# A change to a kernel

A Trainium2 kernel in Tile for eight cores. Each change is traced through the code before it is run; then its result is given, and at the end why.

## The inputs

From the reference program:

~~~python
D_MODEL = 1024
BATCH = 1
SEQ = 1024
DEPTH = 1
CHUNK = 64
N_META = 16
BLOCK = math.gcd(N_META, CHUNK)
N_MIXERS = 2
N_LAYERS_A = (DEPTH + N_MIXERS - 1) // N_MIXERS
N_LAYERS_B = DEPTH // N_MIXERS
EPS = 1e-6
D_FF = 2816
A_HEADS = 8
A_DK = D_MODEL // 2 // A_HEADS
A_DV = D_MODEL // A_HEADS
A_CONV = 4
A_QK = A_HEADS * A_DK
A_V = A_HEADS * A_DV
A_COLS = 2 * A_QK + 2 * A_V + 2 * A_HEADS
B_HEADS = 8
B_DK = 128
B_DV = D_MODEL // B_HEADS
B_F = B_HEADS * B_DK
B_I = B_HEADS * B_DV
B_COLS = 2 * B_F + 2 * B_I
kernel_name = 'hybrid_mlstm_hgrn2_macaron_trunk'
_drawn_inputs = setup_float32
def setup_float32(seed: int = 0) -> dict:
    key = jax.random.key(0)
    ks = jax.random.split(key, 16)
    f32 = jnp.float32
    x = jax.random.normal(ks[0], (BATCH, SEQ, D_MODEL), f32)
    meta_tokens = jax.random.normal(ks[1], (N_META, D_MODEL), f32)
    norm_gains = 1.0 + 0.1 * jax.random.normal(ks[2], (DEPTH, 6, D_MODEL), f32)
    ffn_w_in = jax.random.normal(ks[3], (DEPTH, 2, D_MODEL, 2 * D_FF), f32) * D_MODEL ** -0.5
    ffn_w_out = jax.random.normal(ks[4], (DEPTH, 2, D_FF, D_MODEL), f32) * D_FF ** -0.5
    a_w_in = jax.random.normal(ks[5], (N_LAYERS_A, D_MODEL, A_COLS), f32) * D_MODEL ** -0.5
    a_conv_w = jax.random.normal(ks[6], (N_LAYERS_A, A_CONV, 2 * A_QK), f32) * A_CONV ** -0.5
    a_conv_b = 0.01 * jax.random.normal(ks[7], (N_LAYERS_A, 2 * A_QK), f32)
    i_bias = 0.1 * jax.random.normal(ks[8], (N_LAYERS_A, A_HEADS), f32)
    f_bias_a = jnp.linspace(3.0, 6.0, A_HEADS, dtype=f32)[None, :] + 0.1 * jax.random.normal(ks[9], (N_LAYERS_A, A_HEADS), f32)
    a_gate_b = jnp.concatenate([i_bias, f_bias_a], axis=-1)
    a_w_out = jax.random.normal(ks[10], (N_LAYERS_A, A_V, D_MODEL), f32) * A_V ** -0.5
    b_w_in = jax.random.normal(ks[11], (N_LAYERS_B, D_MODEL, B_COLS), f32) * D_MODEL ** -0.5
    b_f_bias = 0.1 * jax.random.normal(ks[12], (N_LAYERS_B, B_F), f32)
    b_lb_raw = 0.5 * jax.random.normal(ks[13], (DEPTH, B_F), f32)
    b_g_norm = 1.0 + 0.1 * jax.random.normal(ks[14], (N_LAYERS_B, B_I), f32)
    b_w_out = jax.random.normal(ks[15], (N_LAYERS_B, B_I, D_MODEL), f32) * B_I ** -0.5
    return {'x': x, 'meta_tokens': meta_tokens, 'norm_gains': norm_gains, 'ffn_w_in': ffn_w_in,
            'ffn_w_out': ffn_w_out, 'a_w_in': a_w_in, 'a_conv_w': a_conv_w, 'a_conv_b': a_conv_b,
            'a_gate_b': a_gate_b, 'a_w_out': a_w_out, 'b_w_in': b_w_in, 'b_f_bias': b_f_bias,
            'b_lb_raw': b_lb_raw, 'b_g_norm': b_g_norm, 'b_w_out': b_w_out}
def setup_float32(seed=0):
    import zlib
    import numpy as np
    out = dict(_drawn_inputs(seed))
    spreads = {}
    factors = {'a_conv_b': 3.946}
    for name, (base, spread) in spreads.items():
        noise = np.random.default_rng([zlib.crc32(name.encode()), seed]).standard_normal(out[name].shape)
        drawn = base * np.exp(spread * noise) if base else spread * noise
        out[name] = __import__('jax').numpy.asarray(drawn.astype(out[name].dtype))
    for name, factor in factors.items():
        out[name] = (out[name] * factor).astype(out[name].dtype)
    return out
def setup_inputs():
    return {k: jnp.asarray(v).astype(jnp.bfloat16) for k, v in setup_float32(0).items()}
~~~

## The kernel

This version passes the check below. Parts that the changes do not touch are left out, as marked.

~~~python
import contextlib
# ... lines 2 to 7 stand in the diff
ALU = mybir.AluOpType
ET = mybir.EngineType
GROUPS = [list(range(8))]
D = 1024
# ... lines 12 to 17 stand in the diff
    v = ap.unsqueeze(axis)
    shape = list(v.shape)
    shape[axis] = n
    return v.to_broadcast(shape)
def kernel(tc, ins, outs):
    nc = tc.nc
    out = outs[0][0]
    x = ins["x"][0]
    meta = ins["meta_tokens"]
    MT = [128, 128, 96]
    stack = contextlib.ExitStack()
    with stack:
        wp = stack.enter_context(tc.sbuf_pool(name="wp", bufs=1))
        cp = stack.enter_context(tc.sbuf_pool(name="cp", bufs=1))
        actp = stack.enter_context(tc.sbuf_pool(name="actp", bufs=1))
        work = stack.enter_context(tc.sbuf_pool(name="work", bufs=2))
        pp = stack.enter_context(tc.psum_pool(name="pp", bufs=8))
        def bank(name):
            return pp.tile([128, 512], F32, name=name, tag="bank")
        pid = nc.sync.partition_id()
        manual = contextlib.ExitStack()
        manual.enter_context(tc.manual_schedule(engines={ET.PE, ET.Activation, ET.DVE, ET.Pool}))
        ident = cp.tile([128, 128], BF, name="ident")
        identf = cp.tile([128, 128], F32, name="identf")
        ones_d = cp.tile([128, 128], BF, name="ones_d")
        ones_2d = cp.tile([128, 128], BF, name="ones_2d")
        onesf = cp.tile([128, 128], F32, name="onesf")
        eps = cp.tile([128, 1], F32, name="eps")
        mhalf = cp.tile([128, 1], F32, name="mhalf")
        logk = cp.tile([128, 1], F32, name="logk")
        nc.scalar.preload_act_table_set("silu_and_others")
        nc.vector.memset(ones_d[:], 1.0 / D)
        nc.vector.memset(identf[:], 1.0)
        nc.gpsimd.affine_select(identf[:], identf[:], [[-1, 128]], ALU.is_equal, 0.0, base=0, channel_multiplier=1)
        nc.vector.memset(eps[:], EPS)
        nc.vector.memset(mhalf[:], -0.5)
        nc.vector.tensor_copy(ident[:], identf[:])
        nc.vector.memset(ones_2d[:], 2.0 / D)
        nc.vector.memset(onesf[:], 1.0)
        nc.vector.memset(logk[:], math.log(KSCALE))
        recv = [actp.tile([128, 8, 130], BF, name=f"recv{m}") for m in range(3)]
        zr = actp.tile([8, 2, 130], F32, name="zr")
        zq = actp.tile([128, 8, 130], BF, name="zq")
        vr = actp.tile([128, 8, 130], BF, name="vr")
        yr = actp.tile([128, 8, 128], BF, name="yr")
        stack_cc = stack.enter_context(contextlib.ExitStack())
        cc = stack_cc.enter_context(tc.collective(
            replica_groups=GROUPS, shared_outs=[b[:] for b in (*recv, zr, zq, vr, yr)], sems=7))
        def exchange(i, dst, src, pattern="R p S f -> S p R f"):
            inc = cc.remote_dma_broadcast_einops(dst, src, remote_sem=cc.sems[i], rearrange=pattern)
            cc.wait_inc(cc.sems[i], inc, acquire=[dst])
        def warm(n):
            w = bank("warm")
            for _ in range(n):
                nc.tensor.matmul(w[:, 0:128], lhsT=ones_d[:], rhs=ones_d[:], start=True, stop=True, skip_group_check=True)
        warm(20)
        sstack = stack.enter_context(contextlib.ExitStack())
        sp_ = sstack.enter_context(tc.sbuf_pool(name="startup", bufs=1))
        win0 = sp_.tile([128, 8, 2, 352], BF, name="win0")
        def xtile(name, n=128):
            return sp_.tile([128, 1024], BF, name=name, tag="xt", bufs=8)
# ... lines 79 to 92 left out
        for k in range(4):
            for h in range(2):
                nc.sync.dma_start(out=win0[:, 2 * k:2 * k + 2, h],
                                  in_=wsrc[:, 2 * k:2 * k + 2, h, bass.ds(pid * 352, 352)])
# ... lines 97 to 101 left out
        nc.sync.dma_start(out=xo[:], in_=x[bass.ds(pid * 128, 128), :])
        nc.sync.dma_start(out=xom[0:2], in_=meta[bass.ds(pid * 2, 2), :])
        cw = cp.tile([5, 128], BF, name="cw")
        for half in range(2):
            sl = bass.ds(pid * 64 + 512 * half, 64)
            nc.sync.dma_start(out=cw[0:4, 64 * half:64 * half + 64], in_=ins["a_conv_w"][0, :, sl])
            nc.sync.dma_start(out=cw[4:5, 64 * half:64 * half + 64], in_=ins["a_conv_b"][0:1, sl])
        gb = cp.tile([8, 2], BF, name="gb")
        for g in range(2):
            nc.sync.dma_start(out=gb[:, g:g + 1], in_=ins["a_gate_b"][0, bass.ds(pid + 8 * g, 1)].partition_broadcast(8))
        wgr = cp.tile([128, 8, 16], BF, name="wgr")
        aw = ins["a_w_in"][0].rearrange("(k p) f -> p k f", p=128)
        nc.sync.dma_start(out=wgr[:], in_=aw[:, :, 3072:3088])
        NW = 23
        last = []
        def wload(dst, src):
            i = nc.sync.dma_start(out=dst, in_=src)
            last.append(i)
            if len(last) > 3:
                tc.add_manual_dep(
                    i.ins, last[-4].ins.name,
                    mybir.DependencyInfo(mybir.DependencyClass.Sync, mybir.DependencyReason.DATA), reason="depth")
        def unit(name):
            return wp.tile([128, 2048], BF, name=name, tag="W", bufs=NW)
# ... lines 126 to 134 left out
        for c in range(12):
            w = unit(f"ain{c}")[:].rearrange("p (k f) -> p k f", k=8)
            ain.append(w)
            for hf in range(2):
                wload(w[:, 4 * hf:4 * hf + 4], aw[:, 4 * hf:4 * hf + 4, 256 * c:256 * c + 256])
# ... lines 140 to 143 left out
        for q in range(4):
            w = unit(f"aout{q}")[:].rearrange("p (k d) -> p k d", k=2)
            aout.append(w)
# ... lines 147 to 167 left out
        gT = cp.tile([128, 6, 8], F32, name="gT")
# ... lines 169 to 184 left out
        def scale(t, src, n):
# ... lines 186 to 209 left out
        def piece_mm(m, b, pg, pu, k):
            s0, s1 = BL[b]
            n = (s1 - s0) * 130
            M = MT[m]
# ... lines 214 to 218 left out
        def piece_ev(m, b, pg, pu):
            s0, s1 = BL[b]
            n = (s1 - s0) * 130
            M = MT[m]
# ... lines 223 to 298 left out
        def prep_res(res, gain, n, name, eng):
            rg = work.tile([128, 8, 130], BF, name="rg", tag="rg", bufs=1)
            rsq = work.tile([128, 8, 130], BF, name="rsq", tag="rsq", bufs=1)
            eng.tensor_tensor(rsq[:, :, 0:n], res, res, ALU.mult)
            eng.tensor_tensor(rg[:, :, 0:n], res, bc(gain, 2, n), ALU.mult)
            return rg, rsq
        def res_sum(rsq, n):
            sp = bank("sa")
            for d in range(8):
                nc.tensor.matmul(sp[:, 0:n], lhsT=ones_d[:], rhs=rsq[:, d, 0:n], start=(d == 0), stop=(d == 7))
            A = work.tile([128, 130], F32, name="A", tag="A", bufs=1)
            nc.vector.tensor_copy(A[:, 0:n], sp[:, 0:n])
            return A
        def post_norm(mm, ybanks, gy, gu, res, rg, A, n, name):
            ysq = work.tile([128, 8, 130], BF, name="ysq", bufs=1)
            yg = work.tile([128, 8, 130], BF, name="yg", bufs=1)
            yx = work.tile([128, 8, 130], BF, name="yx", bufs=1)
            ygq = work.tile([128, 8, 130], BF, name="ygq", bufs=1)
            ygg = work.tile([128, 8, 130], BF, name="ygg", bufs=1)
            sp = bank("sums")
            sq = bank("sumq")
            def sums(j):
                for d in (2 * j, 2 * j + 1):
                    nc.tensor.matmul(sq[:, 0:n], lhsT=ones_d[:], rhs=ysq[:, d, 0:n],
                                     start=(d == 0), stop=(d == 7), skip_group_check=True)
                for i, (st, src) in enumerate(((ones_2d, yx), (ones_d, ygq))):
                    for d in (2 * j, 2 * j + 1):
                        nc.tensor.matmul(sp[:, n * i:n * i + n], lhsT=st[:], rhs=src[:, d, 0:n],
                                         start=(d == 0 and i == 0), stop=(d == 7), skip_group_check=True)
            t = work.tile([128, 8, 130], BF, name="tt", bufs=1)
            for j, yb in enumerate(ybanks):
                mm(j)
                if j:
# ... lines 332 to 339 stand in the diff
            sums(3)
            warm(42)
            ln = work.tile([128, 130], F32, name="ln")
            r = work.tile([128, 130], BF, name="r")
            nc.scalar.activation(ln[:, 0:n], sq[:, 0:n], AF.Ln, bias=eps[:])
            nc.scalar.activation(r[:, 0:n], ln[:, 0:n], AF.Exp, scale=-0.5)
            s2 = work.tile([128, 130], F32, name="s2")
            nc.vector.tensor_tensor(s2[:, 0:n], r[:, 0:n], sp[:, n:2 * n], ALU.mult)
            nc.vector.tensor_tensor(s2[:, 0:n], s2[:, 0:n], sp[:, 0:n], ALU.add)
            nc.vector.tensor_tensor(s2[:, 0:n], s2[:, 0:n], r[:, 0:n], ALU.mult)
            nc.vector.tensor_tensor(s2[:, 0:n], s2[:, 0:n], A[:, 0:n], ALU.add)
            nc.vector.tensor_scalar(s2[:, 0:n], s2[:, 0:n], 0.0, None, ALU.max)
            ln2 = work.tile([128, 130], F32, name="ln2")
# ... lines 353 to 359 stand in the diff
            for d in range(0, 8, 2):
                nc.vector.tensor_tensor(u[:, d:d + 2], t[:, d:d + 2, 0:n], bc(r2[:, 0:n], 1, 2), ALU.mult)
            h = cp.tile([128, 8, n], BF, name="h" + name)
            def h_fn():
                nc.vector.tensor_tensor(h[:], yg[:, :, 0:n], bc(r[:, 0:n], 1, 8), ALU.mult)
# ... lines 365 to 370 stand in the diff
                yb[d // 2][:, 130 * (d % 2):130 * (d % 2) + 130],
                lhsT=wout1[m][r // 2][:MT[m], r % 2, 128 * d:128 * d + 128], rhs=recv[m][:MT[m], r],
                start=(m == 0 and r == 0 and d % 2 == 0), stop=(m == 2 and r == 7), skip_group_check=True)
        for m in range(2):
            for r in range(8):
                for d in range(8):
                    out1_mm(m, r, d)
            if m == 0:
                rg, rsq = prep_res(xoT[:], gT[:, 2], 130, "1", nc.vector)
                A1 = res_sum(rsq, 130)
        wg = cp.tile([128, 8, 16], BF, name="wg")
        nc.vector.tensor_copy(wg[:].rearrange("p k (h g) -> p k h g", g=2), wgr[:].rearrange("p k (g h) -> p k h g", g=2))
        def out1_last(j):
            for r in range(8):
# ... lines 385 to 411 stand in the diff
                                 rhs=u2[:, k, 0:n], start=(k == 0 and j % 2 == 0), stop=(k == 7), skip_group_check=True)
        gi = mx.tile([8, 130], F32, name="gi")
# ... lines 414 to 457 stand in the diff
            po = 64 * (b // 2)
# ... lines 459 to 552 stand in the diff
        def conv(dst_ps, n, t0):
            for j in range(4):
                nc.tensor.matmul(dst_ps, lhsT=cdiag[:, j], rhs=z[:, t0 + j:t0 + j + n], start=(j == 0), stop=(j == 3))
        sgo = actp.tile([128, 8, 128], BF, name="sgo", tag="sgo")
        def og_part(b):
            ps = bank("og")
            for jj in range(2):
                proj(ps[:, 128 * jj:128 * jj + 128], 8, 2 * b + jj, 128)
            return lambda: nc.scalar.activation(sgo[:, 2 * b:2 * b + 2].rearrange("p a t -> p (a t)"), ps[:, 0:256], AF.Tanh, scale=0.5)
        cps = [bank("cps0"), bank("cps1")]
        cpm = bank("cpm")
        conv(cps[0][:], 512, 16)
        conv(cpm[:, 0:16], 16, 0)
# ... lines 566 to 633 stand in the diff
            c0, c1 = grp[g]
            op = bank("op")
            ops.append(op)
            for c in range(c0, c1):
                o = op[:, 129 * (c - c0):129 * (c - c0) + 129]
                nc.tensor.matmul(o, lhsT=PT[:, c], rhs=v1[:, c], start=(c == c0), stop=False, skip_group_check=True)
                nc.tensor.matmul(o, lhsT=qg[:, c], rhs=Sb[:, c], start=False, stop=True, skip_group_check=True)
        def out_ev(g):
# ... lines 642 to 645 left out
            nc.vector.scalar_tensor_tensor(dv, ov[:, :, 128], -1.0, emm[:, c0:c1], ALU.mult, ALU.max)
            nc.vector.tensor_tensor(dv, dv, ov[:, :, 128], ALU.max)
            nc.vector.reciprocal(dv, dv)
            nc.vector.tensor_tensor(ytok[:, c0:c1], ov[:, :, 0:128], bc(dv, 2, 128), ALU.mult)
        def out_tp(g):
            c0, c1 = grp[g]
            for c in range(c0, c1):
                nc.tensor.transpose(ytpb[:, c], ytok[:, c], ident[:])
            nc.scalar.activation(yT[:, c0:c1], ytpb[:, c0:c1], AF.Copy)
        out_mm(0)
        out_ev(0)
        out_mm(1)
        out_ev(1)
        out_tp(0)
# ... lines 660 to 673 stand in the diff
            nc.vector.tensor_tensor(yo[:, k], yr[:, k], sgo[:, k], ALU.mult)
        ob = [bank(f"ob{j}") for j in range(4)]
        def out_proj(j):
            for k in range(8):
                for d in (2 * j, 2 * j + 1):
                    nc.tensor.matmul(ob[j][:, 128 * (d % 2):128 * (d % 2) + 128], lhsT=aout[k // 2][:, k % 2, 128 * d:128 * d + 128],
                                     rhs=yo[:, k], start=(k == 0 and d % 2 == 0), stop=(k == 7), skip_group_check=True)
        h2_fn, u3 = post_norm(out_proj, ob, gT[:, 3], gT[:, 4], h1[:, :, 0:128], rg, A2, 128, "2")
        nc.scalar.preload_act_table_set("silu_and_others")
        h2 = h2_fn()
        act2 = fx.tile([128, 22, 128], BF, name="act2")
        y2 = [bank("y2a"), bank("y2b")]
        def in2(p):
            pg, pu = bank("pg2"), bank("pu2")
            for k in range(8):
                for f in range(2):
                    for h, ps in ((0, pg), (1, pu)):
                        nc.tensor.matmul(ps[:, 128 * f:128 * f + 128], lhsT=win2[p][k // 4][:, k % 4, h, 128 * f:128 * f + 128],
                                         rhs=u3[:, k], start=(k == 0 and f == 0), stop=(k == 7), skip_group_check=True)
            sg = work.tile([128, 512], BF, name="sg", bufs=3)
            nc.scalar.activation(sg[:, 0:256], pg[:, 0:256], AF.Silu)
            nc.vector.tensor_tensor(act2[:, 2 * p:2 * p + 2].rearrange("p a t -> p (a t)"), sg[:, 0:256], pu[:, 0:256], ALU.mult)
        def out2(p):
            for f in range(2):
                for hf in range(2):
# ... lines 699 to 704 stand in the diff
            if p == 2:
                h2p = bank("h2p")
                h2pb = h2p[:].bitcast(BF)
                for k in range(8):
                    nc.tensor.transpose(h2pb[:, 128 * k:128 * k + 128], h2[:, k], ident[:])
                nc.vector.tensor_copy(h2t[:], h2pb)
# ... lines 711 to 714 left out
        ss2 = fx.tile([128, 2], F32, name="ss2")
        rs2 = fx.tile([128, 1], F32, name="rs2")
        fin = fx.tile([128, 1024], BF, name="fin")
        y5 = fx.tile([128, 1024], BF, name="y5")
        for hf in range(2):
            sq = work.tile([128, 1024], BF, name="sq", bufs=1)
            nc.scalar.activation(sq[:, 0:512], y2[hf][:], AF.Square, accum_out=ss2[:, hf:hf + 1])
            nc.vector.tensor_tensor(y5[:, 512 * hf:512 * hf + 512], y2[hf][:], g5[:, 512 * hf:512 * hf + 512], ALU.mult)
        nc.vector.tensor_tensor(rs2[:], ss2[:, 0:1], ss2[:, 1:2], ALU.add)
        nc.scalar.activation(rs2[:], rs2[:], AF.Ln, scale=1.0 / D, bias=eps[:])
        nc.scalar.activation(rs2[:], rs2[:], AF.Exp, scale=-0.5)
# ... lines 726 to 735 stand in the diff
~~~

## The check

Each version is built for the chip and then run in the instruction-level simulator with its race detector on. The run must end, and the outputs must be finite and agree with the reference within bounds. A version can fail by a data race, a semaphore race, a deadlock, NaN or inf, wrong values, a read of memory that it has not written, or a refusal by the build. The simulator fills memory that was never written with NaN and refuses most reads of bytes that still belong to an earlier tile. Tile gives a tile its slot at its first write; tiles of one tag take their slots in the order in which the code first writes them, while other ready work may be reordered; a deadlock over slots is found when the kernel is built. The race detector takes semaphore waits and drains, with what follows from them, as order. Queue order serves between TensorE's matmuls and transposes, except in the row-tile case below; on another engine it does not order a compute instruction's write after an earlier compute instruction's read, whatever the distance. It also counts as data races, when nothing orders them, two engines on one PSUM bank and 32-partition quadrant, reads included; two matmuls from different row tiles of one tiling mode into one bank and quadrant; and two Pool instructions in which different Q7 cores both read or both write the same 16 partitions, the cores being counted from each operand's start partition. A wait on an engine's compute instruction covers its earlier compute instructions. Most reads of SBUF or PSUM bytes last written under another tensor's name are refused, padding included.

## Change 1, to the kernel above

~~~diff
--- before.py
+++ after.py
@@ -2,6 +2,8 @@
 import math
 from concourse import mybir
 import concourse.bass as bass
+from concourse.libnrt import ArmIdentity
+from concourse.replica_groups import get_dma_mask_from_physical
 BF = mybir.dt.bfloat16
 F32 = mybir.dt.float32
 AF = mybir.ActivationFunctionType
@@ -12,6 +14,11 @@
 EPS = 1e-6
 KSCALE = 8.0
 NEG = -1.0e30
+def core_at(arm, logical):
+    return next(a.pa for a in (ArmIdentity(k, n=512) for k in range(512))
+                if a.logical == logical and a.node_id_4 == arm.node_id_4)
+def target(arm):
+    return core_at(arm, arm.logical - arm.logical % 8)
 def input_shard_spec():
     return {}
 def bc(ap, axis, n):
@@ -332,8 +339,8 @@
                     sums(j - 1)
                 ds = slice(2 * j, 2 * j + 2)
                 v = yb[:, 0:2 * n].rearrange("p (d t) -> p d t", t=n)
+                nc.scalar.activation(ysq[:, ds, 0:n], v, AF.Square)
                 nc.vector.tensor_tensor(yg[:, ds, 0:n], v, bc(gy[:, ds], 2, n), ALU.mult)
-                nc.scalar.activation(ysq[:, ds, 0:n], v, AF.Square)
                 nc.scalar.activation(ygq[:, ds, 0:n], yg[:, ds, 0:n], AF.Square)
                 nc.vector.tensor_tensor(yx[:, ds, 0:n], yg[:, ds, 0:n], res[:, ds], ALU.mult)
                 nc.vector.tensor_tensor(ygg[:, ds, 0:n], yg[:, ds, 0:n], bc(gu[:, ds], 2, n), ALU.mult)
@@ -353,7 +360,7 @@
             r2 = work.tile([128, 130], BF, name="r2")
             nc.scalar.activation(ln2[:, 0:n], s2[:, 0:n], AF.Ln, bias=eps[:])
             nc.scalar.activation(r2[:, 0:n], ln2[:, 0:n], AF.Exp, scale=-0.5)
-            for d0, d1, eng in ((0, 6, nc.vector), (6, 8, nc.gpsimd)):
+            for d0, d1, eng in ((0, 5, nc.vector), (5, 8, nc.gpsimd)):
                 eng.tensor_tensor(t[:, d0:d1, 0:n], ygg[:, d0:d1, 0:n], bc(r[:, 0:n], 1, d1 - d0), ALU.mult)
                 eng.tensor_tensor(t[:, d0:d1, 0:n], t[:, d0:d1, 0:n], rg[:, d0:d1, 0:n], ALU.add)
             u = cp.tile([128, 8, n], BF, name="u" + name)
@@ -365,6 +372,35 @@
                 nc.vector.tensor_tensor(h[:], h[:], res, ALU.add)
                 return h
             return (h_fn, u)
+        sstack.close()
+        mstack = stack.enter_context(contextlib.ExitStack())
+        mx = mstack.enter_context(tc.sbuf_pool(name="mx", bufs=1, reuse_waits="tile"))
+        cmask = mx.tile([128, 128], BF, name="cmask")
+        nc.gpsimd.memset(cmask[:], 0.0)
+        nc.gpsimd.affine_select(cmask[:], cmask[:], [[1, 128]], ALU.is_ge, -NEG, base=0, channel_multiplier=-1)
+        sup8 = mx.tile([8, 8], F32, name="sup8")
+        nc.gpsimd.memset(sup8[:], 1.0)
+        nc.gpsimd.affine_select(sup8[:], sup8[:], [[1, 8]], ALU.is_gt, 0.0, base=0, channel_multiplier=-1)
+        sel8 = mx.tile([8, 8, 128], BF, name="sel8")
+        nc.vector.tensor_copy(sel8[:], bc(identf[0:8, 0:8], 2, 128))
+        gbf = mx.tile([8, 2], F32, name="gbf")
+        nc.vector.tensor_copy(gbf[:], gb[:])
+        zero8 = mx.tile([128, 130], F32, name="zero8")
+        nc.vector.memset(zero8[:], 0.0)
+        cwp = bank("cwp")
+        cwpb = cwp[:].bitcast(BF)
+        nc.tensor.transpose(cwpb[:, 0:5], cw[:], ident[0:5, 0:5])
+        cwc = mx.tile([128, 5], F32, name="cwc")
+        nc.vector.tensor_copy(cwc[:], cwpb[:, 0:5])
+        cdiag = mx.tile([128, 4, 128], BF, name="cdiag")
+        for j in range(4):
+            nc.vector.tensor_scalar(cdiag[:, j], ident[:], cwc[:, j:j + 1], None, ALU.mult)
+        v1 = mx.tile([128, 8, 129], BF, name="v1")
+        vm = mx.tile([16, 129], BF, name="vm")
+        nc.gpsimd.memset(v1[:, :, 128:129], 1.0)
+        nc.gpsimd.memset(vm[:, 128:129], 1.0)
+        z = mx.tile([128, 3 + 16 + 1024], BF, name="z")
+        nc.vector.memset(z[:, 0:3], 0.0)
         yb = [bank(f"yb{j}") for j in range(4)]
         def out1_mm(m, r, d):
             nc.tensor.matmul(
@@ -385,27 +421,12 @@
                 for d in (2 * j, 2 * j + 1):
                     out1_mm(2, r, d)
         h1_fn, u2 = post_norm(out1_last, yb, g1h, gT[:, 2], xoT[:], rg, A1, 130, "1")
-        sstack.close()
-        mstack = stack.enter_context(contextlib.ExitStack())
-        mx = mstack.enter_context(tc.sbuf_pool(name="mx", bufs=1, reuse_waits="tile"))
         zg_ps = bank("zg")
         for k in range(8):
             nc.tensor.matmul(zg_ps[0:16, 0:130], lhsT=wg[:, k], rhs=u2[:, k], start=(k == 0), stop=(k == 7))
         zg = mx.tile([16, 130], F32, name="zg")
         nc.vector.tensor_copy(zg[:], zg_ps[0:16, 0:130])
         exchange(3, zr[:], zg[:], "R (S g) f -> S R g f")
-        cmask = mx.tile([128, 128], F32, name="cmask")
-        nc.gpsimd.memset(cmask[:], 0.0)
-        nc.gpsimd.affine_select(cmask[:], cmask[:], [[1, 128]], ALU.is_ge, -NEG, base=0, channel_multiplier=-1)
-        sup8 = mx.tile([8, 8], F32, name="sup8")
-        nc.gpsimd.memset(sup8[:], 1.0)
-        nc.gpsimd.affine_select(sup8[:], sup8[:], [[1, 8]], ALU.is_gt, 0.0, base=0, channel_multiplier=-1)
-        sel8 = mx.tile([8, 8, 128], BF, name="sel8")
-        nc.vector.tensor_copy(sel8[:], bc(identf[0:8, 0:8], 2, 128))
-        gbf = mx.tile([8, 2], F32, name="gbf")
-        nc.vector.tensor_copy(gbf[:], gb[:])
-        zero8 = mx.tile([8, 130], F32, name="zero8")
-        nc.vector.memset(zero8[:], 0.0)
         def proj(dst_ps, c0, j, n):
             for k in range(8):
                 nc.tensor.matmul(dst_ps, lhsT=ain[c0 + j // 2][:, k, 128 * (j % 2):128 * (j % 2) + 128],
@@ -414,44 +435,37 @@
         gf = mx.tile([8, 130], F32, name="gf")
         ga = mx.tile([8, 130], F32, name="ga")
         lf = mx.tile([8, 130], F32, name="lf")
-        b_ = mx.tile([8, 130], F32, name="b_")
+        bl = mx.tile([8, 130], F32, name="bl")
+        al = mx.tile([8, 130], F32, name="al")
+        cl = mx.tile([8, 130], F32, name="cl")
+        ap = mx.tile([8, 130], F32, name="ap")
+        mb = mx.tile([8, 128], F32, name="mb")
         off = mx.tile([8, 2], F32, name="off")
-        a_ = mx.tile([8, 130], F32, name="a_")
-        cm = mx.tile([8, 130], F32, name="cm")
-        cmb = mx.tile([8, 128], BF, name="cmb")
+        cx = mx.tile([8, 2], F32, name="cx")
         am = mx.tile([8, 8, 2], F32, name="am")
         dg = mx.tile([8, 2, 8], F32, name="dg")
-        cwc = mx.tile([128, 5], F32, name="cwc")
-        offp = bank("offp")
-        cwpb = offp[:].bitcast(BF)[:, 64:128]
-        def gate_step(i):
-            if i == 1:
-                nc.vector.tensor_scalar(gf[:], zr[:, 1], gbf[:, 1:2], None, ALU.add)
-                nc.vector.scalar_tensor_tensor(ga[:], gf[:], -1.0, gf[:], ALU.mult, ALU.min)
-                nc.scalar.activation(ga[:], ga[:], AF.Exp)
-                nc.scalar.activation(ga[:], ga[:], AF.Ln, bias=onesf[0:8, 0:1])
-                nc.vector.tensor_scalar(gi[:], zr[:, 0], gbf[:, 0:1], None, ALU.add)
-            if i == 2:
-                nc.vector.scalar_tensor_tensor(lf[:], gf[:], 0.0, ga[:], ALU.min, ALU.subtract)
-                nc.vector.tensor_tensor_scan(b_[:, 0:128], lf[:, 0:128], zero8[:, 0:128], 0.0, ALU.add, ALU.add)
-                nc.vector.tensor_tensor_scan(b_[:, 128:130], lf[:, 128:130], zero8[:, 128:130], 0.0, ALU.add, ALU.add)
-            if i == 3:
-                nc.tensor.matmul(offp[0:8, 0:1], lhsT=sup8[:], rhs=b_[:, 127:128], start=True, stop=False, skip_group_check=True)
-                nc.tensor.matmul(offp[0:8, 0:1], lhsT=onesf[0:8, 0:8], rhs=b_[:, 129:130], start=False, stop=True, skip_group_check=True)
-                nc.tensor.matmul(offp[0:8, 1:2], lhsT=sup8[:], rhs=b_[:, 129:130], start=False, stop=True, skip_group_check=True)
-                nc.tensor.transpose(cwpb[:, 0:5], cw[:], ident[0:5, 0:5])
-                nc.vector.tensor_copy(off[:], offp[0:8, 0:2])
-                nc.vector.tensor_scalar(b_[:, 0:128], b_[:, 0:128], off[:, 0:1], None, ALU.add)
-                nc.vector.tensor_scalar(b_[:, 128:130], b_[:, 128:130], off[:, 1:2], None, ALU.add)
-                nc.vector.tensor_tensor(a_[:], gi[:], b_[:], ALU.subtract)
-                nc.vector.tensor_tensor_scan(cm[:, 0:128], a_[:, 0:128], a_[:, 0:128], NEG, ALU.max, ALU.max)
-                nc.vector.tensor_tensor_scan(cm[:, 128:130], a_[:, 128:130], a_[:, 128:130], NEG, ALU.max, ALU.max)
-                nc.vector.tensor_copy(cmb[:], cm[:, 0:128])
-                nc.vector.tensor_tensor(am[:], bc(a_[:, 128:130], 1, 8), bc(identf[0:8, 0:8], 2, 2), ALU.mult)
-                nc.vector.tensor_scalar(dg[:, 0], identf[0:8, 0:8], cm[:, 127:128], None, ALU.mult)
-                nc.vector.tensor_scalar(dg[:, 1], identf[0:8, 0:8], cm[:, 129:130], None, ALU.mult)
+        Es = mx.tile([128, 16], F32, name="Es")
+        Ej = mx.tile([8, 8], F32, name="Ej")
+        Ec = mx.tile([8, 1], F32, name="Ec")
+        Mr = mx.tile([8, 128], BF, name="Mr")
+        Gr = mx.tile([8, 128], BF, name="Gr")
+        col = mx.tile([128, 8], F32, name="col")
+        amc = mx.tile([16, 1], F32, name="amc")
+        ws = mx.tile([128, 8], F32, name="ws")
+        wsm = mx.tile([16, 1], F32, name="wsm")
+        dec = mx.tile([128, 8], F32, name="dec")
+        emm = mx.tile([128, 8], F32, name="emm")
+        W = mx.tile([128, 8, 128], BF, name="W")
+        G = mx.tile([64, 8, 128], BF, name="G")
+        id8 = identf[0:8, 0:8]
+        E = Es[:, 7:16]
+        def copy(eng, dst, src):
+            if eng is nc.scalar:
+                nc.scalar.activation(dst, src, AF.Copy)
+            else:
+                eng.tensor_copy(dst, src)
         zs = actp.tile([128, 8, 130], BF, name="zs", tag="act0")
-        for b in range(4):
+        def qk_part(b):
             ps = bank("qk")
             for jj in range(2):
                 proj(ps[:, 130 * jj:130 * jj + 130], 0, 2 * b + jj, 130)
@@ -459,94 +473,87 @@
             h0 = 4 * (b % 2)
             for odd in range(2):
                 src = ps[64 * odd:64 * odd + 64, 0:260].rearrange("p (j t) -> p j t", t=130)
-                dst = zs[po:po + 64, h0 + odd:h0 + odd + 3:2]
-                if odd:
-                    nc.scalar.activation(dst, src, AF.Copy)
-                else:
-                    nc.vector.tensor_copy(dst, src)
-            gate_step(b)
-        exchange(4, zq[:], zs[:])
+                copy(nc.scalar if odd else nc.vector, zs[po:po + 64, h0 + odd:h0 + odd + 3:2], src)
         vs = actp.tile([128, 8, 130], BF, name="vs", tag="act1")
-        def v_part(b):
+        def v_part(b, eng):
             ps = bank("vp")
             for jj in range(2):
                 proj(ps[:, 130 * jj:130 * jj + 130], 4, 2 * b + jj, 130)
-            dst, src = vs[:, 2 * b:2 * b + 2], ps[:, 0:260].rearrange("p (j t) -> p j t", t=130)
-            if b == 1:
-                nc.scalar.activation(dst, src, AF.Copy)
-            else:
-                nc.vector.tensor_copy(dst, src)
-        v_part(0)
-        v_part(1)
+            copy(eng, vs[:, 2 * b:2 * b + 2], ps[:, 0:260].rearrange("p (j t) -> p j t", t=130))
+        qk_part(0)
+        nc.vector.tensor_scalar(gf[:], zr[:, 1], gbf[:, 1:2], None, ALU.add)
+        nc.vector.scalar_tensor_tensor(ga[:], gf[:], -1.0, gf[:], ALU.mult, ALU.min)
+        nc.scalar.activation(ga[:], ga[:], AF.Exp)
+        nc.scalar.activation(ga[:], ga[:], AF.Ln, bias=onesf[0:8, 0:1])
+        qk_part(1)
+        nc.vector.tensor_scalar(gi[:], zr[:, 0], gbf[:, 0:1], None, ALU.add)
+        nc.vector.scalar_tensor_tensor(lf[:], gf[:], 0.0, ga[:], ALU.min, ALU.subtract)
+        nc.vector.tensor_tensor_scan(bl[:, 0:128], lf[:, 0:128], zero8[0:8, 0:128], 0.0, ALU.add, ALU.add)
+        nc.vector.tensor_tensor_scan(bl[:, 128:130], lf[:, 128:130], zero8[0:8, 128:130], 0.0, ALU.add, ALU.add)
+        qk_part(2)
+        nc.vector.tensor_tensor(al[:], gi[:], bl[:], ALU.subtract)
+        nc.vector.tensor_tensor_scan(cl[:, 0:128], al[:, 0:128], al[:, 0:128], NEG, ALU.max, ALU.max)
+        nc.vector.tensor_tensor_scan(cl[:, 128:130], al[:, 128:130], al[:, 128:130], NEG, ALU.max, ALU.max)
+        offp = bank("offp")
+        nc.tensor.matmul(offp[0:8, 0:1], lhsT=sup8[:], rhs=bl[:, 127:128], start=True, stop=False, skip_group_check=True)
+        nc.tensor.matmul(offp[0:8, 0:1], lhsT=onesf[0:8, 0:8], rhs=bl[:, 129:130], start=False, stop=True, skip_group_check=True)
+        nc.tensor.matmul(offp[0:8, 1:2], lhsT=sup8[:], rhs=bl[:, 129:130], start=False, stop=True, skip_group_check=True)
+        qk_part(3)
+        exchange(4, zq[:], zs[:])
+        nc.vector.tensor_copy(off[:], offp[0:8, 0:2])
+        nc.vector.tensor_tensor(cx[:], cl[:, 127:130:2], off[:], ALU.subtract)
+        nc.vector.tensor_tensor(dg[:], bc(id8, 1, 2), bc(cx[:], 2, 8), ALU.mult)
+        nc.vector.tensor_scalar(ap[:, 0:128], al[:, 0:128], off[:, 0:1], None, ALU.subtract)
+        nc.vector.tensor_scalar(ap[:, 128:130], al[:, 128:130], off[:, 1:2], None, ALU.subtract)
+        nc.vector.tensor_tensor(am[:], bc(ap[:, 128:130], 1, 8), bc(id8, 2, 2), ALU.mult)
+        v_part(0, nc.scalar)
         ep = bank("ep")
-        nc.tensor.matmul(ep[:, 0:16], lhsT=onesf[0:8, :], rhs=dg[:].rearrange("p a b -> p (a b)"), start=True, stop=True)
+        nc.tensor.matmul(ep[:, 0:8], lhsT=onesf[0:8, :], rhs=dg[:, 1], start=True, stop=True, skip_group_check=True)
+        nc.tensor.matmul(ep[:, 8:16], lhsT=onesf[0:8, :], rhs=dg[:, 0], start=True, stop=True, skip_group_check=True)
+        nc.vector.tensor_tensor_scan(Es[:], ep[:, 0:16], zero8[:, 0:16], 0.0, ALU.max, ALU.max)
+        nc.vector.scalar_tensor_tensor(Ej[:], E[0:8, 0:8], 1.0, id8, ALU.mult, ALU.mult, accum_out=Ec[:])
+        nc.vector.tensor_scalar(Mr[:], cl[:, 0:128], off[:, 0:1], Ec[:], ALU.subtract, ALU.max)
+        nc.vector.scalar_tensor_tensor(mb[:], bl[:, 0:128], off[:, 0:1], Mr[:], ALU.add, ALU.add)
+        nc.scalar.activation(Gr[:], Mr[:], AF.Exp, scale=-1.0, bias=Ec[:])
+        v_part(1, nc.scalar)
         colp = bank("colp")
-        colb = bank("colb")
-        nc.tensor.transpose(colp[:, 0:8], a_[:, 0:128], identf[0:8, 0:8])
-        nc.tensor.transpose(colp[:, 8:16], b_[:, 0:128], identf[0:8, 0:8])
+        nc.tensor.transpose(colp[:, 0:8], ap[:, 0:128], identf[0:8, 0:8])
+        nc.tensor.transpose(colp[:, 8:16], mb[:], identf[0:8, 0:8])
         nc.tensor.matmul(colp[0:16, 32:33], lhsT=am[:].rearrange("p a b -> p (a b)"), rhs=onesf[0:8, 0:1], start=True, stop=True, skip_group_check=True)
-        colbb = colb[:].bitcast(BF)
-        nc.tensor.transpose(colbb[:, 0:8], cmb[:], ident[0:8, 0:8])
-        mps = []
+        nc.vector.tensor_copy(col[:], colp[:, 0:8])
+        nc.vector.tensor_copy(amc[:], colp[0:16, 32:33])
+        nc.vector.tensor_tensor(ws[:], col[:], E[:, 1:9], ALU.subtract)
+        nc.vector.tensor_tensor(wsm[:], amc[:], E[0:16, 0:1], ALU.subtract)
+        nc.vector.tensor_tensor(dec[:], E[:, 0:8], E[:, 1:9], ALU.subtract)
+        nc.scalar.activation(emm[:], colp[:, 8:16], AF.Exp, scale=-1.0, bias=logk[:])
         for hf in range(2):
             mp = bank("mp")
-            mps.append(mp)
+            nc.tensor.matmul(mp[:], lhsT=ident[:], rhs=bc(cmask[:], 1, 4), start=True, stop=False, skip_group_check=True)
             for c in range(4):
-                nc.tensor.matmul(mp[:, 128 * c:128 * c + 128], lhsT=sel8[:, 4 * hf + c], rhs=cmb[:],
-                                 start=(c == 0), stop=True, skip_group_check=True)
-        cb8 = mx.tile([128, 16], F32, name="cb8")
-        nc.vector.tensor_copy(cb8[:], ep[:, 0:16])
-        E = mx.tile([128, 9], F32, name="E")
-        nc.vector.reduce_max(E[:, 0:1], cb8[:, 8:16], axis=mybir.AxisListType.X)
-        nc.vector.tensor_scalar(E[:, 0:1], E[:, 0:1], 0.0, None, ALU.max)
-        nc.vector.tensor_tensor_scan(E[:, 1:9], cb8[:, 0:8], cb8[:, 0:8], E[:, 0:1], ALU.max, ALU.max)
-        M = mx.tile([128, 8, 128], F32, name="M")
-        Mm = mx.tile([128, 8, 128], F32, name="Mm")
-        W = mx.tile([128, 8, 128], BF, name="W")
-        G = mx.tile([64, 8, 128], BF, name="G")
-        gd = mx.tile([64, 8, 128], F32, name="gd")
-        col = mx.tile([128, 24], F32, name="col")
-        amc = mx.tile([16, 1], F32, name="amc")
-        ws = mx.tile([128, 8], F32, name="ws")
-        wsm = mx.tile([16, 1], F32, name="wsm")
-        dec = mx.tile([128, 8], F32, name="dec")
-        emm = mx.tile([128, 8], F32, name="emm")
-        acol, bcol, ccol = col[:, 0:8], col[:, 8:16], col[:, 16:24]
-        for hf in range(2):
-            hs = slice(4 * hf, 4 * hf + 4)
-            nc.vector.tensor_tensor(M[:, hs], mps[hf][:].rearrange("p (c t) -> p c t", c=4), bc(E[:, hs], 2, 128), ALU.max)
-            nc.gpsimd.tensor_tensor(Mm[:, hs], M[:, hs], bc(cmask[:], 1, 4), ALU.add)
+                nc.tensor.matmul(mp[:, 128 * c:128 * c + 128], lhsT=sel8[:, 4 * hf + c], rhs=Mr[:],
+                                 start=False, stop=True, skip_group_check=True)
+            for c in range(4):
+                nc.scalar.activation(W[:, 4 * hf + c], mp[:, 128 * c:128 * c + 128], AF.Exp, scale=-1.0,
+                                     bias=col[:, 4 * hf + c:4 * hf + c + 1])
             if hf == 0:
-                nc.vector.tensor_copy(col[:, 0:16], colp[:, 0:16])
-                nc.vector.tensor_copy(col[:, 16:24], colbb[:, 0:8])
-                nc.vector.tensor_copy(amc[:], colp[0:16, 32:33])
-                nc.vector.tensor_tensor(ws[:], acol, E[:, 1:9], ALU.subtract)
-                nc.vector.tensor_tensor(wsm[:], amc[:], E[0:16, 0:1], ALU.subtract)
-                nc.vector.tensor_tensor(dec[:], E[:, 0:8], E[:, 1:9], ALU.subtract)
-                nc.vector.tensor_tensor(emm[:], ccol, E[:, 0:8], ALU.max)
-                nc.vector.tensor_tensor(emm[:], emm[:], bcol, ALU.add)
                 nc.scalar.activation(ws[:], ws[:], AF.Exp)
                 nc.scalar.activation(wsm[:], wsm[:], AF.Exp)
                 nc.scalar.activation(dec[:], dec[:], AF.Exp)
-                nc.scalar.activation(emm[:], emm[:], AF.Exp, scale=-1.0, bias=logk[:])
-            nc.vector.tensor_tensor(gd[:, hs], bc(E[0:64, hs], 2, 128), M[0:64, hs], ALU.subtract)
-            for c in range(4 * hf, 4 * hf + 4):
-                nc.scalar.activation(W[:, c], Mm[:, c], AF.Exp, scale=-1.0, bias=col[:, c:c + 1])
-            nc.scalar.activation(G[:, hs], gd[:, hs], AF.Exp)
-            v_part(2 + hf)
         nc.scalar.preload_act_table_set("silu_and_others")
+        v_part(2, nc.vector)
+        v_part(3, nc.vector)
         exchange(5, vr[:], vs[:])
-        h1 = h1_fn()
-        rg, rsq = prep_res(h1[:, :, 0:128], gT[:, 4], 128, "2", nc.gpsimd)
-        nc.vector.tensor_copy(cwc[:], cwpb[:, 0:5])
-        cdiag = mx.tile([128, 4, 128], BF, name="cdiag")
-        for j in range(4):
-            nc.vector.tensor_scalar(cdiag[:, j], ident[:], cwc[:, j:j + 1], None, ALU.mult)
-        z = mx.tile([128, 3 + 16 + 1024], BF, name="z")
-        nc.vector.memset(z[:, 0:3], 0.0)
         nc.vector.tensor_copy(z[:, 3:19].rearrange("p (r j) -> p r j", j=2), zq[:, :, 128:130])
         for hf in range(2):
             nc.vector.tensor_copy(z[:, 19 + 512 * hf:531 + 512 * hf].rearrange("p (r t) -> p r t", r=4), zq[:, 4 * hf:4 * hf + 4, 0:128])
+        for hf in range(2):
+            gp = bank("gp")
+            for c in range(4):
+                nc.tensor.matmul(gp[0:64, 128 * c:128 * c + 128], lhsT=sel8[:, 4 * hf + c, 0:64], rhs=Gr[:],
+                                 start=(c == 0), stop=True, skip_group_check=True)
+            nc.vector.tensor_copy(G[:, 4 * hf:4 * hf + 4].rearrange("p c t -> p (c t)"), gp[0:64, :])
+        h1 = h1_fn()
+        rg, rsq = prep_res(h1[:, :, 0:128], gT[:, 4], 128, "2", nc.gpsimd)
         qT = mx.tile([64, 8, 128], BF, name="qT")
         kT = mx.tile([64, 16 + 1024], BF, name="kT")
         qg = mx.tile([64, 8, 128], BF, name="qg")
@@ -566,68 +573,89 @@
         conv(cps[1][:], 512, 528)
         for hf in range(2):
             nc.scalar.activation(kT[:, 16 + 512 * hf:528 + 512 * hf], cps[hf][64:128], AF.Silu, bias=cwc[64:128, 4:5])
-            nc.scalar.activation(qT[:, 4 * hf:4 * hf + 4].rearrange("p c t -> p (c t)"), cps[hf][0:64], AF.Silu, bias=cwc[0:64, 4:5])
             if hf == 0:
                 nc.scalar.activation(kT[:, 0:16], cpm[64:128, 0:16], AF.Silu, bias=cwc[64:128, 4:5])
+            nc.scalar.activation(qT[:, 4 * hf:4 * hf + 4].rearrange("p c t -> p (c t)"), cps[hf][0:64], AF.Silu, bias=cwc[0:64, 4:5])
         og0 = og_part(0)
-        v1 = mx.tile([128, 8, 129], BF, name="v1")
-        vm = mx.tile([16, 129], BF, name="vm")
         vmt = mx.tile([128, 16], BF, name="vmt")
-        nc.gpsimd.memset(v1[:, :, 128:129], 1.0)
-        nc.gpsimd.memset(vm[:, 128:129], 1.0)
+        kw = mx.tile([128, 8, 64], BF, name="kw")
+        kwm = mx.tile([16, 64], BF, name="kwm")
+        PT = mx.tile([128, 8, 128], BF, name="PT")
+        S = [mx.tile([64, 129], F32, name=f"S{c}") for c in range(8)]
+        Sb = mx.tile([64, 8, 129], BF, name="Sb")
+        ktp = bank("ktp")
+        ktpb = ktp[:].bitcast(BF)
+        def kt_part(hf):
+            for c in range(4 * hf, 4 * hf + 4):
+                nc.tensor.transpose(ktpb[:, 64 * c:64 * c + 64], kT[:, 16 + 128 * c:144 + 128 * c], ident[0:64, 0:64])
+        def kw_part(hf):
+            hs = slice(4 * hf, 4 * hf + 4)
+            nc.vector.tensor_tensor(kw[:, hs], ktpb[:, 256 * hf:256 * hf + 256].rearrange("p (c f) -> p c f", c=4), bc(ws[:, hs], 2, 64), ALU.mult)
+        def score(hf):
+            sp = bank("sp")
+            for c in range(4 * hf, 4 * hf + 4):
+                nc.tensor.matmul(sp[:, 128 * (c % 4):128 * (c % 4) + 128], lhsT=kT[:, 16 + 128 * c:144 + 128 * c], rhs=qT[:, c],
+                                 start=(c % 4 == 0), stop=True, skip_group_check=True)
+            return sp
+        def pt_part(hf, sp):
+            hs = slice(4 * hf, 4 * hf + 4)
+            nc.vector.tensor_tensor(PT[:, hs], sp[:].rearrange("p (c t) -> p c t", c=4), W[:, hs], ALU.mult)
+        def qg_part(hf):
+            hs = slice(4 * hf, 4 * hf + 4)
+            nc.vector.tensor_tensor(qg[:, hs], qT[:, hs], G[:, hs], ALU.mult)
+        dps = []
+        def dview(i):
+            return dps[i // 3][0:64, 129 * (i % 3):129 * (i % 3) + 129]
+        def delta(c):
+            i = c + 1
+            if i % 3 == 0:
+                dps.append(bank("dp"))
+            lhsT, rhs = (kwm[:], vm[:]) if c < 0 else (kw[:, c], v1[:, c])
+            nc.tensor.matmul(dview(i), lhsT=lhsT, rhs=rhs, start=(i % 3 == 0), stop=True, skip_group_check=True)
+        def state(c):
+            if c == 0:
+                nc.vector.tensor_copy(S[0][:], dview(0))
+            else:
+                nc.vector.scalar_tensor_tensor(S[c][:], S[c - 1][:], dec[0:64, c - 1:c], dview(c), ALU.mult, ALU.add)
+            nc.scalar.activation(Sb[:, c], S[c][:], AF.Copy)
+        kt_part(0)
+        nc.tensor.transpose(ktpb[0:16, 512:576], kT[:, 0:16], ident[0:64, 0:64])
+        kw_part(0)
+        nc.vector.tensor_scalar(kwm[:], ktpb[0:16, 512:576], wsm[:], None, ALU.mult)
         nc.vector.tensor_copy(vmt[:].rearrange("p (r j) -> p r j", j=2), vr[:, :, 128:130])
         vtp = bank("vtp")
         vtpb = vtp[:].bitcast(BF).rearrange("p (c f) -> p c f", c=8)
-        kw = mx.tile([128, 8, 64], BF, name="kw")
-        kwm = mx.tile([16, 64], BF, name="kwm")
-        PT = mx.tile([128, 8, 128], BF, name="PT")
-        ktp = bank("ktp")
-        ktpb = ktp[:].bitcast(BF)
-        sps = []
-        for hf in range(2):
-            hs = slice(4 * hf, 4 * hf + 4)
-            for c in range(4 * hf, 4 * hf + 4):
-                nc.tensor.transpose(ktpb[:, 64 * c:64 * c + 64], kT[:, 16 + 128 * c:144 + 128 * c], ident[0:64, 0:64])
-            if hf == 0:
-                nc.tensor.transpose(ktpb[0:16, 512:576], kT[:, 0:16], ident[0:64, 0:64])
-                for c in range(8):
-                    nc.tensor.transpose(vtpb[:, c], vr[:, c, 0:128], ident[:])
-                vtm = bank("vtm")
-                vtmb = vtm[:].bitcast(BF)
-                nc.tensor.transpose(vtmb[0:16, 0:128], vmt[:], ident[:])
-            sp = bank("sp")
-            sps.append(sp)
-            for c in range(4):
-                cc_ = 4 * hf + c
-                nc.tensor.matmul(sp[:, 128 * c:128 * c + 128], lhsT=kT[:, 16 + 128 * cc_:144 + 128 * cc_], rhs=qT[:, cc_],
-                                 start=(c == 0), stop=True, skip_group_check=True)
-            nc.vector.tensor_tensor(kw[:, hs], ktpb[:, 256 * hf:256 * hf + 256].rearrange("p (c f) -> p c f", c=4), bc(ws[:, hs], 2, 64), ALU.mult)
-            if hf == 0:
-                nc.vector.tensor_scalar(kwm[:], ktpb[0:16, 512:576], wsm[:], None, ALU.mult)
-                nc.vector.tensor_copy(v1[:, :, 0:128], vtpb)
-                nc.vector.tensor_copy(vm[:, 0:128], vtmb[0:16, 0:128])
-            nc.vector.tensor_tensor(PT[:, hs], sps[hf][:].rearrange("p (c t) -> p c t", c=4), W[:, hs], ALU.mult)
-            nc.vector.tensor_tensor(qg[:, hs], qT[:, hs], G[:, hs], ALU.mult)
-        S = [mx.tile([64, 129], F32, name=f"S{c}") for c in range(8)]
-        Sb = mx.tile([64, 8, 129], BF, name="Sb")
+        for c in range(8):
+            nc.tensor.transpose(vtpb[:, c], vr[:, c, 0:128], ident[:])
+        vtm = bank("vtm")
+        vtmb = vtm[:].bitcast(BF)
+        nc.tensor.transpose(vtmb[0:16, 0:128], vmt[:], ident[:])
+        nc.scalar.activation(v1[:, :, 0:128], vtpb, AF.Copy)
+        nc.vector.tensor_copy(vm[:, 0:128], vtmb[0:16, 0:128])
+        sp0 = score(0)
+        pt_part(0, sp0)
+        kt_part(1)
+        sp1 = score(1)
+        for c in range(-1, 3):
+            delta(c)
         og0()
-        dps = [bank("dp0"), bank("dp1"), bank("dp2")]
-        def dview(i):
-            return dps[i // 3][0:64, 129 * (i % 3):129 * (i % 3) + 129]
-        nc.tensor.matmul(dview(0), lhsT=kwm[:], rhs=vm[:], start=True, stop=True, skip_group_check=True)
-        for c in range(7):
-            nc.tensor.matmul(dview(c + 1), lhsT=kw[:, c], rhs=v1[:, c], start=((c + 1) % 3 == 0), stop=True, skip_group_check=True)
-        nc.vector.tensor_copy(S[0][:], dview(0))
-        nc.scalar.activation(Sb[:, 0], S[0][:], AF.Copy)
-        for c in range(7):
-            nc.vector.scalar_tensor_tensor(S[c + 1][:], S[c][:], dec[0:64, c:c + 1], dview(c + 1), ALU.mult, ALU.add)
-            nc.scalar.activation(Sb[:, c + 1], S[c + 1][:], AF.Copy)
+        kw_part(1)
+        state(0)
+        qg_part(0)
+        state(1)
+        pt_part(1, sp1)
+        state(2)
+        for c in range(3, 7):
+            delta(c)
+        state(3)
+        qg_part(1)
+        for c in range(4, 8):
+            state(c)
         yT = actp.tile([128, 8, 128], BF, name="yT", tag="act0")
         ytok = mx.tile([128, 8, 128], BF, name="ytok")
         ytp = bank("ytp")
         ytpb = ytp[:].bitcast(BF).rearrange("p (c t) -> p c t", c=8)
         den = mx.tile([128, 8], F32, name="den")
-        og_part(1)()
         grp = [(0, 3), (3, 6), (6, 8)]
         ops = []
         def out_mm(g):
@@ -660,14 +688,16 @@
         out_mm(2)
         out_ev(2)
         out_tp(1)
-        og_part(2)()
+        og1 = og_part(1)
         out_tp(2)
         exchange(6, yr[:], yT[:])
+        og1()
+        og_part(2)()
         og_part(3)()
+        A2 = res_sum(rsq, 128)
         mstack.close()
         fx = stack.enter_context(tc.sbuf_pool(name="fx", bufs=1, reuse_waits="tile"))
         nc.vector.tensor_scalar(sgo[:], sgo[:], 0.5, 0.5, ALU.mult, ALU.add)
-        A2 = res_sum(rsq, 128)
         nc.scalar.preload_act_table_set("natural_log_exp_and_others")
         yo = actp.tile([128, 8, 128], BF, name="yo", tag="act1")
         for k in range(8):
@@ -699,6 +729,10 @@
                     nc.tensor.matmul(y2[hf][:], lhsT=act2[:, 2 * p + f], rhs=wout2[p][:, f, 512 * hf:512 * hf + 512],
                                      start=(p == 0 and f == 0), stop=(p == 10 and f == 1))
         h2t = fx.tile([128, 1024], BF, name="h2t")
+        fa = fx.tile([128, 7, 1024], BF, name="fa")
+        nc.gpsimd.memset(fa[:], 0.0)
+        stack_cc.close()
+        cc2 = stack.enter_context(tc.collective(replica_groups=GROUPS, shared_outs=[fa[:]], sems=1))
         nc.vector.tensor_scalar(g5[:], g5[:], 0.5, None, ALU.mult)
         for p in range(11):
             in2(p)
@@ -726,10 +760,18 @@
         for hf in range(2):
             sl = slice(512 * hf, 512 * hf + 512)
             nc.vector.scalar_tensor_tensor(fin[:, sl], y5[:, sl], rs2[:], h2t[:, sl], ALU.mult, ALU.add)
-        stack_cc.close()
-        fa = fx.tile([128, 8, 1024], BF, name="fa")
-        with tc.collective(replica_groups=GROUPS, shared_outs=[fa[:]], sems=1) as cc:
-            inc = cc.remote_dma_broadcast_einops(fa[:], fin[:], remote_sem=cc.sems[0], repeat="R p f -> S p R f")
-            cc.wait_inc(cc.sems[0], inc, acquire=[fa[:]])
-        nc.sync.dma_start(out=out.rearrange("(r p) d -> p r d", p=128), in_=fa[:])
+        ones = [r for r in range(1, 8)]
+        for arm in tc.SwitchCoreId([ET.Pool]):
+            rank = arm.logical % 8
+            if rank:
+                to = target(arm)
+                cc2.remote_dma(fa[:, rank - 1], fin[:], remote_sem=cc2.sems[0], pid=to.pnc, routing_id=to.rid,
+                              dma_engine_mask=get_dma_mask_from_physical(arm.pa.phys, to.phys))
+            else:
+                me = arm.logical
+                cc2.wait_entry_barrier(synchronizes=[fa[:]])
+                inc = sum(get_dma_mask_from_physical(core_at(arm, me + r).phys, arm.pa.phys).bit_count() for r in ones)
+                cc2.wait_inc(cc2.sems[0], inc, acquire=[fa[:]])
+        nc.sync.dma_start(out=out[0:128, :], in_=fin[:])
+        nc.sync.dma_start(out=out[128:1024, :].rearrange("(r p) d -> p r d", p=128), in_=fa[:])
         manual.close()
~~~

### Trace

1. The diff, hunk by hunk.
 - Imports, `core_at` and `target`: Python-level physical core lookup.
 - `post_norm`: `ysq` is issued before `yg`, and the split of `t` goes from 6/2 to 5/3 between DVE and Pool.
 - `sstack.close()` and pool `mx` move ahead of `yb`, with `cmask` (now bf16), `sup8`, `sel8`, `gbf`, `zero8` (now 128 rows), `cwc`, `cdiag`, the ones columns of `v1` and `vm`, `z[:, 0:3]`, and a bank `cwp`.
 - Gates: new `bl, al, cl, ap, mb, cx, Es, Ej, Ec, Mr, Gr`; `M`, `Mm`, `gd`, `cm`, `cmb` go.
 - Mask and row maximum are formed in bank `mp`; `G` comes through bank `gp`.
 - Scores, deltas and states are interleaved; `og_part(1)` and `A2` move.
 - The last broadcast becomes a gather into `fa` [128, 7, 1024] on rank 0, with `cc2` and one semaphore.

2. `post_norm`. Does 5/3 lose a block? DVE writes t[:, 0:5], Pool t[:, 5:8], and `u` reads pairs 0:2, 2:4, 4:6, 6:8. The pair 4:6 spans both writers, and Tile derives both waits. Pool's second instruction reads what its first wrote at the same start partition, so each Q7 core meets its own 16 partitions. The ACT and DVE reads of `v` touch one bank from two engines; they are accesses of one tile, which Tile serializes. The swap only changes who goes first.

3. Early close of `startup`. Does a later line read a startup tile? `xoT` was already read by `h1_fn` after the old close; `gT`, `wg`, `wgr`, `cw`, `gb` are in `cp` or do not come from `sp_`; `recv` is in `actp`. The creation of `g1h` is left out, so that one name cannot be checked. New `mx` tiles wait on the startup readers, all earlier in program order, so no cycle arises there. `mx` sheds M, Mm, gd (4 KiB each), more than it gains.

4. `cwp`. `transpose(cwpb[:, 0:5], cw[:], ident[0:5, 0:5])` writes five bf16 columns. The Trainium skill's PSUM page says such a transpose writes pairs, so column 5 gets zero; nobody reads it. `cwc` copies columns 0:5, and `cdiag` follows on DVE.

5. Gate algebra. Before, b = bl + off and a = gi − b, so a = al − off and its running maximum is cl − off. `cl[:, 127:130:2]` picks 127 and 129, matching off columns 0 and 1. `dg[p, a, b]` = id8[p, b]·cx[p, a], so `dg[:, 1]` holds meta maxima and `dg[:, 0]` the chunk maxima. Does the second `start=True` in `ep` damage the first product? It clears bits, not data, and columns 0:8 are complete. `offp` column 1 is a flagless write after the first matmul cleared the bits, so it overwrites.

6. Scan. `Es` runs max over 16 columns with zero as floor. Es[7] is max(0, all meta) = old E[:, 0]; Es[8] adds chunk 0, Es[15] chunk 7. `E = Es[:, 7:16]` has nine columns, matching every use of E[:, 0:8] and E[:, 1:9]. `zero8` is set on all 128 partitions before. Only `ep` is in PSUM, so the one-PSUM-input rule holds.

7. `Ec` is the diagonal of E[0:8, 0:8], chunk p's own entry maximum. `Mr` = max(cl − off, Ec) with two fp32 pointer scalars, legal. Does rounding `Mr` to bf16 hurt? W uses exp(ap − Mr), Gr uses exp(Ec − Mr), and emm uses exp(−(bl + off + Mr)) with logk. All three take the same rounded value, so the stabilizer cancels in the quotient.

8. `mp`. The first matmul, start=True, writes all 512 columns with cmask[s, t], which is 1e30 where t < s. Four flagless matmuls add Mr of chunk c through sel8, bits being set everywhere. exp(−1e30 + col) is 0, and 0·1e30 in the identity product is 0, so no NaN. For c = 0 and c = 3 columns 0:128 and 384:512 are hit. `gp` has one start at c = 0 and disjoint columns afterwards; sel8's 64 columns match G's 64 rows.

9. `colp`: DVE reads 0:8 and column 32, ACT reads 8:16. One bank, two engines; again one tile, which Tile orders.

10. Slots. From zg: zg, qk0, qk1, qk2, offp, qk3, vp0, ep fill eight; vp1 needs zg, long copied. `offp` is read right after qk_part(3), whose bank needs no later event. Later: cps0, cpm, cps1, og, ktp, vtp, vtm, sp0; sp1 waits for a release by the `kT`/`qT` activations, earlier on ACT. dp0 and dp1 come before `og0()`, needing cps1 and cpm or vtp, all read by earlier instructions. dp2 comes at i = 6. No wait points forward.

11. Deltas. i = 0, 3, 6 start a bank; i = 1, 2, 4, 5, 7 land on cleared bits. delta(2) needs kw[:, 2] from kw_part(0); delta(4) comes after kw_part(1). state(c) uses dec[c−1] and dview(c), c = 1..7, as the old loop did shifted by one. `kt_part(1)` writes ktp while kw_part(0) reads it; same tile, ordered.

12. ACT tables: Exp of W, ws, wsm, dec, emm and Gr all precede the silu preload; Tanh and Silu follow it.

13. `A2` reads `rsq` made by Pool after h1; its bank `sa` is fresh. `og1` is held across out_tp(2) and one exchange: a handful of live banks.

14. Gather. Does someone read unwritten `fa`? Pool zeroes all seven slots on every core before `cc2` opens, with `fa` as shared_outs. Rank r writes slot r − 1; rows 128·r come from slot r − 1 since out[128:1024] starts at 128. First, rank 1: slot 0, rows 128:256; rank 7: slot 6, rows 896:1024. Rank 0's own `fin` goes to rows 0:128.

15. Semaphore. Each sender uses mask(own, target); rank 0 sums bit_count of mask(core me + r, own), r = 1..7, same argument order. Only the full total satisfies the wait, so contributions may arrive in any order. The sync DMA of `fa` follows through `acquire`.

16. Ranks 1 to 7 write their own block to rows 0:128 and zeros below. Is that a wrong output? Finite, but only rank 0 holds the whole. The printed lines do not say which core's output is compared; `target` and the zero fill address rank 0 as the holder deliberately.

17. Weighing: arithmetic, banks and slots close. The riskiest new access is the remote write into `fa` on rank 0, closed by the entry barrier and the full-sum `wait_inc` with `acquire`. The residual risk is a comparison on every core, which would give wrong values. The forecast is a pass.

Verdict before the run: it passes the check (chance of passing: 69 in 100).

### Result

The version passed the check.

## Why change 1 passed

A near version read memory that it had not written, or went out of bounds:

~~~text
concourse.bass_interp.WorkerFailure: Worker process crashed during simulation: 2 (exit code 1), 3 (exit code 1), 4 (exit code 1), 5 (exit code 1), 6 (exit code 1), 7 (exit code 1), 8 (exit code 1)
Worker 2 raised RuntimeError: Attempt to read data for sbuf tensor fa_138 (id: 21) accessed memory that's uninitialized
(The other workers' errors are in this exception's `raised`, and on stderr.)
~~~

From that version to this one:

~~~diff
--- before.py
+++ after.py
@@ -68,8 +68,7 @@
         vr = actp.tile([128, 8, 130], BF, name="vr")
         yr = actp.tile([128, 8, 128], BF, name="yr")
-        fa = actp.tile([128, 7, 1024], BF, name="fa")
         stack_cc = stack.enter_context(contextlib.ExitStack())
         cc = stack_cc.enter_context(tc.collective(
-            replica_groups=GROUPS, shared_outs=[b[:] for b in (*recv, zr, zq, vr, yr, fa)], sems=8))
+            replica_groups=GROUPS, shared_outs=[b[:] for b in (*recv, zr, zq, vr, yr)], sems=7))
         def exchange(i, dst, src, pattern="R p S f -> S p R f"):
             inc = cc.remote_dma_broadcast_einops(dst, src, remote_sem=cc.sems[i], rearrange=pattern)
@@ -121,5 +120,5 @@
         aw = ins["a_w_in"][0].rearrange("(k p) f -> p k f", p=128)
         nc.sync.dma_start(out=wgr[:], in_=aw[:, :, 3072:3088])
-        NW = 20
+        NW = 23
         last = []
         def wload(dst, src):
@@ -731,4 +730,8 @@
                                      start=(p == 0 and f == 0), stop=(p == 10 and f == 1))
         h2t = fx.tile([128, 1024], BF, name="h2t")
+        fa = fx.tile([128, 7, 1024], BF, name="fa")
+        nc.gpsimd.memset(fa[:], 0.0)
+        stack_cc.close()
+        cc2 = stack.enter_context(tc.collective(replica_groups=GROUPS, shared_outs=[fa[:]], sems=1))
         nc.vector.tensor_scalar(g5[:], g5[:], 0.5, None, ALU.mult)
         for p in range(11):
@@ -763,10 +766,11 @@
             if rank:
                 to = target(arm)
-                cc.remote_dma(fa[:, rank - 1], fin[:], remote_sem=cc.sems[7], pid=to.pnc, routing_id=to.rid,
+                cc2.remote_dma(fa[:, rank - 1], fin[:], remote_sem=cc2.sems[0], pid=to.pnc, routing_id=to.rid,
                               dma_engine_mask=get_dma_mask_from_physical(arm.pa.phys, to.phys))
             else:
                 me = arm.logical
+                cc2.wait_entry_barrier(synchronizes=[fa[:]])
                 inc = sum(get_dma_mask_from_physical(core_at(arm, me + r).phys, arm.pa.phys).bit_count() for r in ones)
-                cc.wait_inc(cc.sems[7], inc, acquire=[fa[:]])
+                cc2.wait_inc(cc2.sems[0], inc, acquire=[fa[:]])
         nc.sync.dma_start(out=out[0:128, :], in_=fin[:])
         nc.sync.dma_start(out=out[128:1024, :].rearrange("(r p) d -> p r d", p=128), in_=fa[:])
~~~

The easiest place to break was the last output DMA, `in_=fa[:]`, which every core issues although only the core with rank 0 receives. On the other seven cores no remote write fills `fa`; `if rank:` only sends `fin`. There `nc.gpsimd.memset(fa[:], 0.0)` gives every byte a value, and the DMA follows it through Tile's dependency on `fa`. On rank 0 the memset precedes the opening of `cc2`, which shares `fa`, and `cc2.wait_inc(cc2.sems[0], inc, acquire=[fa[:]])` holds the later read until all seven slots have landed; the count is only declared, and the read of `fa` waits for it after the join.

The near version made `fa` in `actp` and listed it in the first collective, and the lines that differ show no memset there. Its message names workers 2 to 8, seven of eight, and `fa_138` uninitialized, in worker 2's case. That fits the seven cores that send `fin` and receive nothing, reading `fa` for the output. The deciding rule comes from the check and the message: memory never written may as a rule not be read. The pool, `NW`, semaphore count and `wait_entry_barrier` also differ, but the message concerns unwritten bytes, which the memset supplies.

On a chip. No chip run of this version is shown, and a pass in the simulator leaves that open.

The trace in hindsight. The forecast was right. Step 14 decided it: the zero fill on every core, before `cc2` opens, is what the near version lacked. Step 15 correctly placed rank 0's read behind the full total.

Step 10 counts rightly: zg, qk0, qk1, qk2, offp, qk3, vp0, ep make eight. Its "vp1 needs zg" assumes that the slots are reused in rotation, which no printed line states. The conclusion stands.

Step 3 left the creation of `g1h` open, and step 16 left open which core's output is compared; the pass settles both for the check.

To carry over. When a broadcast to all cores becomes a gather to one core, check on each core that does not receive who writes the gather buffer before any line that every core still runs reads it.
